# A change to a kernel

A Trainium2 kernel in raw Bass. Each change is traced through the code before it is run; then its result is given, and at the end why.

## The inputs

From the reference program:

~~~python
D_MODEL = 1024
BATCH = 1
SEQ = 512
DEPTH = 2
CTX_LEN = 256
GRID_W = 64
HEAD_DIM = 64
N_MIXERS = 4
GROUP_WIDTH = D_MODEL // N_MIXERS
GROUP_HEADS = GROUP_WIDTH // HEAD_DIM
Q_BLOCK = 128
MLA_NOPE = HEAD_DIM
MLA_ROPE = HEAD_DIM // 2
MLA_V = HEAD_DIM
MLA_KV_RANK = D_MODEL // 8
SWA_KV_HEADS = GROUP_HEADS // 2
SWA_WINDOW = 128
SWA_BLOCK = 128
NA_KH = 8
NA_KW = 16
NA_QB_W = 16
NA_KB_W = NA_QB_W + NA_KW
RET_CHUNK = 128
PEER_HEADS = 8
PEER_NKEYS = 128
PEER_EXPERTS = PEER_NKEYS * PEER_NKEYS
PEER_TOPK = 16
PEER_DKEY = 256
PEER_TOKEN_BLOCK = 128
ADA_CHUNKS = 6
ROPE_BASE = 10000.0
EPS = 1e-6
NEG_INF = -1e30
IN_SPLITS = (
    GROUP_HEADS * (MLA_NOPE + MLA_ROPE),
    MLA_KV_RANK,
    MLA_ROPE,
    GROUP_HEADS * HEAD_DIM,
    SWA_KV_HEADS * HEAD_DIM,
    SWA_KV_HEADS * HEAD_DIM,
    GROUP_WIDTH,
    GROUP_WIDTH,
    GROUP_WIDTH,
    GROUP_WIDTH,
    GROUP_WIDTH,
    GROUP_WIDTH,
    GROUP_WIDTH,
    GROUP_WIDTH,
)
def setup_inputs(seed: int = 0) -> dict:
    key = jax.random.key(seed)
    ks = jax.random.split(key, 26)
    f32 = jnp.float32
    L, D, H = DEPTH, D_MODEL, GROUP_HEADS
    nrm = lambda k, shape, s: jax.random.normal(k, shape, f32) * s
    gain = lambda k, shape: 1.0 + 0.02 * jax.random.normal(k, shape, f32)
    decay0 = jnp.asarray(np.log(2.0 ** (5 + np.arange(H)) - 1.0), f32)
    return {
        "x": nrm(ks[0], (BATCH, SEQ, D), 1.0),
        "c": nrm(ks[1], (BATCH, D), 1.0),
        "ctx": nrm(ks[2], (BATCH, CTX_LEN, D), 1.0),
        "c_ctx": nrm(ks[3], (D,), 1.0),
        "ada_w": nrm(ks[4], (L, D, ADA_CHUNKS * D), 0.5 * D ** -0.5),
        "ada_b": nrm(ks[5], (L, ADA_CHUNKS * D), 0.01),
        "norm_mix_g": gain(ks[6], (L, D)),
        "w_in": nrm(ks[7], (L, D, IN_WIDTH), D ** -0.5),
        "mla_kv_norm_g": gain(ks[8], (L, MLA_KV_RANK)),
        "mla_w_ukv": nrm(ks[9], (L, MLA_KV_RANK, H * (MLA_NOPE + MLA_V)), MLA_KV_RANK ** -0.5),
        "swa_sink": nrm(ks[10], (L, H), 0.5),
        "na_rpb": nrm(ks[11], (L, H, 2 * NA_KH - 1, 2 * NA_KW - 1), 0.1),
        "ret_decay_f": decay0 + nrm(ks[12], (L, H), 0.1),
        "ret_decay_b": decay0 + nrm(ks[13], (L, H), 0.1),
        "ret_gn_f": gain(ks[14], (L, GROUP_WIDTH)),
        "ret_gn_b": gain(ks[15], (L, GROUP_WIDTH)),
        "mix_beta": gain(ks[16], (L, D)),
        "w_out": nrm(ks[17], (L, D, D), D ** -0.5),
        "norm_ffn_g": gain(ks[18], (L, D)),
        "peer_wq": nrm(ks[19], (L, D, PEER_HEADS * PEER_DKEY), D ** -0.5),
        "peer_k1": nrm(ks[20], (L, PEER_NKEYS, PEER_DKEY // 2), (PEER_DKEY // 2) ** -0.5),
        "peer_k2": nrm(ks[21], (L, PEER_NKEYS, PEER_DKEY // 2), (PEER_DKEY // 2) ** -0.5),
        "peer_u": nrm(ks[22], (L, PEER_EXPERTS, D), D ** -0.5),
        "peer_v": nrm(ks[23], (L, PEER_EXPERTS, D), 0.5),
        "final_norm_g": gain(ks[24], (D,)),
    }
def setup_inputs(seed=0):
    import zlib
    import numpy as np
    out = dict(_drawn_inputs(seed))
    spreads = {}
    factors = {'ada_b': 2.798,
     'norm_mix_g': 4.054,
     'mla_kv_norm_g': 8.0,
     'swa_sink': 8.0,
     'na_rpb': 8.0,
     'ret_gn_f': 7.492,
     'ret_gn_b': 7.307,
     'mix_beta': 5.813,
     'norm_ffn_g': 24.704,
     'final_norm_g': 8.216}
    for name, (base, spread) in spreads.items():
        noise = np.random.default_rng([zlib.crc32(name.encode()), seed]).standard_normal(out[name].shape)
        drawn = base * np.exp(spread * noise) if base else spread * noise
        out[name] = jnp.asarray(drawn.astype(out[name].dtype))
    for name, factor in factors.items():
        out[name] = (out[name] * factor).astype(out[name].dtype)
    return out
~~~

## The kernel

This version passes the check below. Parts that the changes do not touch are left out, as marked.

~~~python
from contextlib import ExitStack
import numpy as np
import concourse.bass as bass
from concourse import mybir
F32 = mybir.dt.float32
U32 = mybir.dt.uint32
ALU = mybir.AluOpType
ACT = mybir.ActivationFunctionType
AX = mybir.AxisListType.X
P = 128
D = 1024
KD = D // P
LAYERS = 2
NCTX, NLAT = 256, 512
TILES = (NCTX + NLAT) // P
CT = NCTX // P
TOK = NCTX + NLAT
# ... lines 18 to 26 left out
CH = 512
GROUP_K = 4
WRING = 3
# ... lines 30 to 32 left out
MOD_ORDER = ("mla", "swa", "na")
MOD_PAIRS = {"mla": (0, 1, 3, 4, 6, 7, 9, 10), "swa": (0, 2, 4, 6, 8, 10), "na": (0, 2, 4, 6, 8, 10)}
MOD_KINDS = {"mla": (0, MOD_FIRST, 8), "swa": (1, 0, 6), "na": (1, 6, 6)}
MOD_MOST = 8
MOD_WIDE = 2 * (MOD_MOST - 1)
PH, NKEYS, TOPK = 8, 128, 16
SLOTS = PH * TOPK
# ... lines 40 to 44 left out
HEADS_UPFRONT = 2
# ... lines 46 to 51 left out
AHEAD_TILES = TILES - 1
# ... lines 53 to 55 left out
UVRING = 9
DGRING = 8
BATCH = 2
# ... lines 59 to 123 left out
def first_layer_counts():
    c = {}
    for value, names in (
# ... lines 127 to 148 left out
        (2 * HEADS_UPFRONT + len(AHEAD), "nq nqe"),
        (2 * HEADS_UPFRONT, "ns nse"),
    ):
        for name in names.split():
            c[name] = value
    return c
def ring_at(layer, i, s):
    n = SLOTS * (i + TILES * layer) + s
    return n % UVRING, 16 * (n // UVRING + 1), (n - UVRING) // BATCH + 1
def groups(layer):
    tiles = list(range((0, CT)[layer], TILES))
    return tiles[:FIRST_GROUP[layer]], tiles[FIRST_GROUP[layer]:]
def query_done(n_, j):
    if n_:
        return next(q for q in range(REST_PAIRS) if KD * 2 * PH * (q + 1) // REST_PAIRS >= KD * (j + 1))
    return (KD * (j + 1) - 1 - 2 * KD * HEADS_UPFRONT) // BLOCKS_A_PAIR
# ... lines 165 to 178 left out
def rows_early(layer):
    return 3 if groups(layer)[1] else TILES - CT
# ... lines 181 to 183 left out
def nb_(which, layer):
    return 2 * TILES * layer + TILES * which
def width(spans):
    return sum(w for _, w in spans)
def build(nc, a, out):
    ctx = ExitStack()
    with ctx:
# ... lines 191 to 193 left out
        def S(name):
            if name not in sems:
                sems[name] = ctx.enter_context(nc.semaphore(name))
            return sems[name]
        xs = sb("xs", [P, TILES, D])
        hT = sb("hT", [P, KD, TOK])
        yT = sb("yT", [P, KD, TOK])
        wring = sb("wring", [P, WRING, GROUP_K, CH])
        ident = sb("ident", [P, P])
# ... lines 203 to 214 left out
        stat = sb("stat", [P, 4, 8])
        att = sb("att", [P, 6, 32])
        X_WORDS = 101 * 256
        X = sb("X", [P, X_WORDS])
        ps = ctx.enter_context(nc.psum_tensor("ps", [P, 8, 512], F32))
        def view(at, shape, dt=None):
            n = int(np.prod(shape))
            assert at + n <= X_WORDS, (at, shape)
            v = X[:, at:at + n]
            if dt is not None:
                v = v.bitcast(dt)
            if len(shape) == 2:
                v = v.rearrange("p (a b) -> p a b", b=shape[1])
            elif len(shape) == 3:
                v = v.rearrange("p (a b c) -> p a b c", b=shape[1], c=shape[2])
            elif len(shape) == 4:
                v = v.rearrange("p (a b c d) -> p a b c d", b=shape[1], c=shape[2], d=shape[3])
            return v
        K = 256
# ... lines 234 to 244 left out
        ckvT = view(63 * K, [TOK]); kr_cols = ckvT[0:32, :]; ckv = view(66 * K, [TILES, P])
        rq = view(0, [2, TOK]); rk = view(6 * K, [2, TOK]); rkr = view(12 * K, [TILES, GW])
        rv = view(18 * K, [TILES, GW]); gate = view(24 * K, [TILES, 2 * GW])
        qd = view(42 * K, [2, 2, TOK]); dt_ = view(54 * K, [2, HEADS, P]); rtab = view(58 * K, [4, P])
# ... lines 249 to 255 stand in the diff
        krrow = view(69 * K, [TILES, MLA_QK])
        rsm = sb("rsm", [P, 64])
        uvr = view(0, [UVRING, 2 * D])
        qTb = view(72 * K, [2, NLAT]); stage = view(76 * K, [2, NLAT])
        nrow = view(72 * K, [2, D]); spill = view(72 * K, [2, CH])
        scn = view(80 * K, [2, 2, NKEYS])
        tk = view(82 * K, [2, NKEYS]); cand = view(83 * K, [TOPK, TOPK]); cand2 = view(84 * K, [TOPK * TOPK])
        oh = view(85 * K, [TOPK, TOPK]); v12 = view(86 * K, [2, TOPK]); i12 = view(86 * K + 32, [2, TOPK], U32)
        i12f = view(86 * K + 64, [2, TOPK]); pos = view(86 * K + 96, [TOPK], U32); pab = view(86 * K + 112, [2, TOPK], U32)
# ... lines 265 to 274 stand in the diff
        gstage = small[:, 2 * SLOTS:3 * SLOTS]; istage = small[:, 3 * SLOTS:4 * SLOTS].bitcast(U32)
        top = small[:, 4 * SLOTS:5 * SLOTS].rearrange("p (h k) -> p h k", k=TOPK)
        gx = small[:, 5 * SLOTS:7 * SLOTS].rearrange("p (a b) -> p a b", b=SLOTS)
        istage_2 = small[:, 7 * SLOTS:8 * SLOTS].bitcast(U32)
        istages = (istage, istage_2)
        def by_columns(g):
            return wring[:, g % WRING, :, :].rearrange("p a b -> p (a b)").rearrange("p (k n) -> p k n", n=CH // 2)
        counts = first_layer_counts()
        def B(name, layer):
            return counts[name] if layer else 0
        scores_d = nc.dram_tensor("scores", (TILES, P, 2 * PH, NKEYS), F32, kind="Internal").ap()
        ahead_d = nc.dram_tensor("ahead", (len(AHEAD), P, CH), F32, kind="Internal").ap()
        mods = nc.dram_tensor("mods", (LAYERS, 2, 6 * D), F32, kind="Internal").ap()
        block = ctx.enter_context(nc.Block())
        LAST = LAYERS - 1
        first_out = [0, CT]
        @block.sync
        def _(sp):
            sp.dma_start(cE, a["c"]).then_inc(S("c_in"), 16)
            done, halves = [], [0]
            def send(L, w, col, name, count, split):
                for half in range(2):
                    g = len(done)
                    if g >= WRING:
                        sp.wait_ge(S(done[g - WRING][0]), done[g - WRING][1])
                    w3 = w.rearrange("(k p) n -> p k n", p=P)
                    if split:
                        sp.dma_start(wring[:, g % WRING, :, :], w3[:, half * GROUP_K:(half + 1) * GROUP_K, col:col + CH]).then_inc(S(f"w{g % WRING}"), 16)
                    else:
                        c0 = col + half * CH // 2
                        sp.dma_start(by_columns(g), w3[:, :, c0:c0 + CH // 2]).then_inc(S(f"w{g % WRING}"), 16)
                    if split and half == 0:
                        halves[0] += 1
                        done.append(("w_half", halves[0]))
                    elif split:
                        done.append((name, B(name, L) + count))
                    else:
                        done.append((name, B(name, L) + count - (0 if half else 2)))
# ... lines 313 to 315 left out
            sp.dma_start(xs[:, CT:TILES, :], a["x"].rearrange("(t p) d -> p t d", p=P)).then_inc(S("in"), 16)
            sp.dma_start(swam[:, :, :], a["c_swa"].rearrange("p (a b) -> p a b", b=P)).then_inc(S("in"), 16)
            sp.dma_start(ptab[:, :], a["c_pos"]).then_inc(S("in"), 16)
            sp.dma_start(rope16[:, :, :, :, :].rearrange("p a b c d -> p (a b c d)"), a["c_rope16"]).then_inc(S("in"), 16)
            sp.dma_start(rope32[:, :, :, :, :].rearrange("p a b c d -> p (a b c d)"), a["c_rope32"]).then_inc(S("in"), 16)
            sp.dma_start(iota[:, :], a["c_iota"]).then_inc(S("in"), 16)
            for c in range(1, MOD_FIRST):
                send(0, a["ada_w"][0], c * CH, "mpp", c + 1, True)
            for L in range(LAYERS):
                made = TILES - first_out[L]
                stream = [(a["w_in"][L], col, name, count, split) for col, name, count, split in (
                    (C_QCKV, "c0", TILES, True), (C_SWA, "c1", TILES, True), (C_NAQK, "c2", 4, False),
                    (C_NAV_RQ, "c3", 4, False), (C_RKV, "c4", len(made_late(L)), True), (C_GATE, "c5", made if L == 0 else 1, True))]
                after = {}
# ... lines 330 to 337 stand in the diff
                        send(*m)
                    if L and i == 3:
                        sp.wait_ge(S("sd0"), B("sd0", L))
                        sp.wait_ge(S("sd1"), B("sd1", L))
                        sp.wait_ge(S("a_o"), att_base("na", L) // 2)
                        for dst, n0, n1, c0, c1 in ((rkr[:, 0:AHEAD_TILES, :], 0, AHEAD_TILES, 0, GW),
                                                    (rv[:, 0:AHEAD_TILES, :], 0, AHEAD_TILES, GW, 2 * GW),
# ... lines 345 to 350 stand in the diff
                    send(L, a["w_in"][L + 1], C_RKV, "nq", 2 * HEADS_UPFRONT + AHEAD_TILES, True)
                    send(L, a["w_in"][L + 1], C_GATE, "nq", 2 * HEADS_UPFRONT + len(AHEAD), True)
            for t in range(TILES - CT):
                sp.wait_ge(S("fin"), t + 1)
                sp.dma_start(out[t * P:(t + 1) * P, :], xs[:, CT + t, :]).then_inc(S("out"), 16)
            sp.wait_ge(S("out"), 16 * (TILES - CT))
        @block.tensor
        def _(pe):
            wg = [0]
            def take(n=2):
                g = wg[0]
                for i in range(n):
                    pe.wait_ge(S(f"w{(g + i) % WRING}"), 16 * ((g + i) // WRING + 1))
                wg[0] += n
                return g
            def wsl(g, k, c0, c1):
                return wring[:, (g + k // GROUP_K) % WRING, k % GROUP_K, c0:c1]
            def rows_chunk(L, tiles, ready, between=None, ctx_from=0, free=None):
                for half in range(2):
                    g = take(1)
                    order = [(i, kk) for kk in range(GROUP_K) for i in range(len(tiles))]
                    if half:
                        order.sort()
                    for i, kk in order:
                        k, t = half * GROUP_K + kk, tiles[i]
                        if k == 0 and free:
                            free(t)
                        c0 = ctx_from if L == LAST and t < CT else 0
                        m = pe.matmul(ps[:, t, c0:CH], hT_or_y[0][:, k, t * P:(t + 1) * P],
                                      wring[:, g % WRING, kk, c0:CH], start=(k == 0), stop=(k == KD - 1))
                        if k == KD - 1 and t != tiles[-1]:
                            m.then_inc(ready, 1)
                    if half == 0:
                        m.then_inc(S("w_half"), 1)
                        if between:
                            between()
                m.then_inc(ready, 1)
            hT_or_y = [hT]
            for L in range(LAYERS):
# ... lines 390 to 417 left out
                def late_parts(kind, i):
# ... lines 419 to 421 left out
                    at = MOD_WIDE - 2 * i
# ... lines 423 to 519 left out
                def attention(kind):
                    ab = att_base(kind, L)
                    items = attention_items(kind, L)
                    N = len(items)
# ... lines 524 to 532 left out
                    def scores(i):
# ... lines 534 to 538 left out
                        at = 0
                        for first, w in spans:
                            done = 0
# ... lines 542 to 664 left out
                for i in range(n + 1):
# ... lines 666 to 674 left out
                    if i >= 1:
# ... lines 676 to 688 left out
                        m.then_inc(S("ro"), 1)
                    if i >= 4:
                        turn_out(i - 4)
                pe.wait_ge(S("oc"), B("oc", L) + n)
                def last_outputs():
# ... lines 694 to 740 stand in the diff
                def query(group, n_, j, k):
                    c0, N, at = group[0] * P, len(group) * P, later_cols(n_, j)
                    if k == 0:
# ... lines 744 to 751 left out
                    if k == KD - 1:
                        m.then_inc(S("fq"), 1)
# ... lines 754 to 834 left out
        def _(act):
# ... lines 836 to 844 left out
            for L in range(LAYERS):
# ... lines 846 to 848 left out
                if L:
                    act.wait_ge(S("layer"), L)
                def load_bias(c):
                    act.dma_start(adab[0:1, c % 2, :], a["ada_b"][0:1, c * CH:(c + 1) * CH]).then_inc(S(f"ab{c % 2}"), 16)
                def load_late_bias(kind):
                    M, c, n_ = MOD_KINDS[kind]
                    act.dma_start(mod_late[1][0:n_, :], a["ada_b"][M:M + 1, c * CH:(c + n_) * CH].rearrange("o (c n) -> (o c) n", n=CH)).then_inc(S("ab0"), 16)
                def head_rows(c):
                    act.wait_ge(S("mpp"), c + 1)
                    if c >= 2:
                        act.wait_ge(S("mps"), c - 1)
                        load_bias(c)
                    nc.scalar.activation(mrow[:, c % 2, :], ps[:, 6 + c % 2, :], ACT.Copy).then_inc(S("mpc"), 1)
# ... lines 862 to 868 stand in the diff
                    M, c, n_ = MOD_KINDS[kind]
                    act.wait_ge(S("mpp"), B("mpp", M) + c + n_)
                    if b:
                        act.wait_ge(S("bst"), 32 * b)
                    nc.scalar.activation(mod_late[0], ps[:, 6, :], ACT.Copy).then_inc(S("bpc"), 1)
                def late_out(kind):
                    b = MOD_ORDER.index(kind)
                    M, c, n_ = MOD_KINDS[kind]
                    act.wait_ge(S("bps"), b + 1)
                    if b + 1 < len(MOD_ORDER):
                        load_late_bias(MOD_ORDER[b + 1])
                    nc.scalar.activation(mod_late[0][0:2 * MOD_MOST, :], ps[0:2 * MOD_MOST, 6, :], ACT.Copy).then_inc(S("brow"), 1)
# ... lines 881 to 909 stand in the diff
                    act.wait_ge(S("in"), 16 * 7)
                    squares(0, range(TILES))
                    head_rows(2)
                    head_shift(1)
                    head_rows(3)
                def norm(tag, tiles):
                    for i, t in list(enumerate(tiles))[AHEAD_TILES if L else 0:]:
                        act.wait_ge(S("n_ht"), nb_(tag, L) + i + 1)
                        b = 2 * (i % 2)
                        nc.scalar.activation(hT[:, :, t * P:(t + 1) * P],
                                             ps[:, b:b + 2, :].rearrange("p a (k q) -> p (a k) q", q=P), ACT.Copy).then_inc(S("n_hT"), 1)
# ... lines 921 to 970 left out
                def attention(kind):
                    ab = att_base(kind, L)
                    items = attention_items(kind, L)
                    N = len(items)
# ... lines 975 to 1065 left out
                if L < LAST:
                    act.wait_ge(S("bst"), 32 * len(MOD_ORDER))
                for j in range(len(tiles) + 4):
                    if j < len(tiles):
                        act.wait_ge(S("oc"), B("oc", L) + j + 1)
                        if j:
                            act.wait_ge(S("gv"), B("gv", L) + j)
                        nc.scalar.activation(osq, on[:, j % 3, :], ACT.Square).then_inc(S("osq"), 1)
                    if 1 <= j <= len(tiles):
                        act.wait_ge(S("gv"), B("gv", L) + j)
                        nc.scalar.activation(rsm[:, 20:28], rsm[:, 12:20], ACT.Sqrt, scale=1.0 / HD, bias=eps[:, 0:1]).then_inc(S("gr"), 1)
                    if j >= 4:
                        q, t = j - 4, tiles[j - 4]
                        act.wait_ge(S("ryt"), B("ryt", L) + q + 1)
# ... lines 1080 to 1089 stand in the diff
                    nc.scalar.activation(hT[:, :, t * P:(t + 1) * P], ps[:, b:b + 2, :].rearrange("p a (k q) -> p (a k) q", q=P), ACT.Copy).then_inc(S("n_hT"), 1)
                def first_query_out(j):
# ... lines 1092 to 1098 stand in the diff
                    act.wait_ge(S("fq"), B("fq", L) + 2 * PH * n_ + j + 1)
                    if n_ or j >= 2:
                        act.wait_ge(S("fs"), B("fs", L) + 2 * PH * n_ + j - 1)
                    nc.scalar.activation(qTb[:, j % 2, at:N], ps[:, 4 + j % 2, at:N], ACT.Copy).then_inc(S("fqe"), 1)
# ... lines 1103 to 1114 left out
                        act.wait_ge(S(f"istg{before % 2}"), B(f"istg{before % 2}", L) + PH * (before // 2) + hb + 1)
                    act.dma_start(scn[:, h % 2, :, :], scores_d[i + lo, :, 2 * h:2 * h + 2, :]).then_inc(S(f"sl{h % 2}"), 16)
                def exp_head(i, h):
# ... lines 1118 to 1129 stand in the diff
                query_out(first, 0, 2)
                query_out(first, 0, 3)
                for i in range(rows_early(L), len(tiles)):
                    row_out(i)
                exp_head(0, 1)
                if L < LAST:
                    act.wait_ge(S("bst"), 32 * len(MOD_ORDER))
                def load_gate(s):
                    act.dma_start(gtab, mods[L, s:s + 1, 5 * D:6 * D].partition_broadcast(P).rearrange("a b (c d) -> a (b c) d", d=NCTX)).then_inc(S("gt2"), 16)
# ... lines 1139 to 1155 left out
                def expert_gelus(i, ahead):
                    with_rest = rest and i == len(first) - 1
                    for q in range(SLOTS // BATCH):
# ... lines 1159 to 1185 left out
                            act.wait_ge(S("xf"), B("xf", L) + i)
                            for t in range(CT, TILES - 1):
                                last_squares(t)
# ... lines 1189 to 1195 stand in the diff
                                    act.wait_ge(S("n_sq"), nb_(0, L + 1) + t + 1)
                                if q == NEXT_TABLES_AT + 1 + AHEAD_TILES:
                                    nc.scalar.activation(stat[:, 1, t:t + 1], stat[:, 0, t:t + 1], ACT.Sqrt, scale=1.0 / D, bias=eps[:, 0:1]).then_inc(S("n_rt"), 1)
                                if q == next_norm_at(t) + 3:
                                    act.wait_ge(S("n_ht"), nb_(0, L + 1) + t + 1)
                                    b = 4 + 2 * (t % 2)
                                    nc.scalar.activation(hT[:, :, t * P:(t + 1) * P], ps[:, b:b + 2, :].rearrange("p a (k q) -> p (a k) q", q=P), ACT.Copy).then_inc(S("n_hT"), 1)
# ... lines 1203 to 1205 left out
                    act.wait_ge(S("em"), B("em", L) + (SLOTS // BATCH) * (i + 1))
# ... lines 1207 to 1213 left out
        def _(v):
# ... lines 1215 to 1233 left out
            m.then_inc(S("silu"), 1)
            v.wait_ge(S("n_tab"), 16)
            for c in (2, 3):
# ... lines 1237 to 1243 stand in the diff
                v.wait_ge(S("frt"), t - CT + 1)
                link(v.reciprocal(stat[:, 2, t:t + 1], stat[:, 1, t:t + 1]))
                x4 = xs[:, t, :].rearrange("p (a b) -> p a b", b=NCTX)
                v.scalar_tensor_tensor(x4, x4, stat[:, 2, t:t + 1], final_gain, ALU.mult, ALU.mult).then_inc(S("fin"), 1)
            for L in range(LAYERS):
                n = f"_{L}"
                lo = first_out[L]
# ... lines 1251 to 1263 stand in the diff
                        v.wait_ge(S("n_rt"), nb_(tag, L) + i + 1)
# ... lines 1265 to 1272 stand in the diff
                def rope(x1, x2, cos, sin, tmp):
                    v.tensor_tensor(tmp[0], x1, cos, ALU.mult)
                    v.tensor_tensor(tmp[1], x2, sin, ALU.mult)
# ... lines 1276 to 1279 left out
                v.wait_ge(S("n_hT"), nb_(0, L) + TILES)
# ... lines 1281 to 1312 left out
                def attention(kind):
                    ab = att_base(kind, L)
                    items = attention_items(kind, L)
                    N = len(items)
# ... lines 1317 to 1395 left out
                for j in range(n + 3):
# ... lines 1397 to 1417 left out
                    if j >= 3:
# ... lines 1419 to 1424 left out
                        v.tensor_tensor(o, o, rsm[:, 28:36].unsqueeze(2).to_broadcast([P, 8, HD]), ALU.mult).then_inc(S("rm"), 1)
                    if 2 <= j <= n + 1:
                        q = j - 2
# ... lines 1428 to 1448 stand in the diff
                    link.then_max(m)
                    for w in halves:
# ... lines 1451 to 1492 left out
                def scores_in(group, n_, j):
                    N, at = len(group) * P, later_cols(n_, j)
# ... lines 1495 to 1498 left out
                def first_scores_in(j):
                    v.wait_ge(S("ns"), B("ns", L) + j + 1)
                    v.tensor_copy(scn[:, j // 2, j % 2, :], ps[:, 6 + j % 2, 0:P]).then_inc(S("nse"), 1)
                def staged(w):
                    return stage[:, w, 0:P]
                if L < LAST:
                    v.wait_ge(S("bst"), 32 * len(MOD_ORDER))
                v.wait_ge(S("kn"), B("kn", L) + HEADS)
                link(v.tensor_tensor(ident2, ident[:, 0:HD], ident[:, HD:P], ALU.add))
                for h in range(HEADS_UPFRONT):
                    first_scores_in(2 * h)
                    first_scores_in(2 * h + 1)
                    v.wait_ge(S("nse"), B("nse", L) + 2 * h + 2)
# ... lines 1512 to 1519 stand in the diff
                    v.wait_ge(S("em"), B("em", L) + NQ * (i + 1))
                    gj = gjunk.rearrange("p (a b) -> p a b", b=CH)
                    v.tensor_copy(gj[0:HD], ps[0:HD, 0:2, :])
                    v.tensor_copy(gj[HD:P], ps[HD:P, 2:4, :]).then_inc(S("evac"), 1)
                def accumulate(i):
# ... lines 1525 to 1529 left out
                    g4 = gjunk.rearrange("p (a b) -> p a b", b=NCTX)
                    v.tensor_tensor(g4, g4, gtab, ALU.mult).then_inc(S("xa"), 1)
                    v.wait_ge(S("xa"), B("xa", L) + i + 1)
# ... lines 1533 to 1547 stand in the diff
                    for q in range(NQ):
# ... lines 1549 to 1555 stand in the diff
                        s_ = q * BATCH
                        both = slice(s_, s_ + BATCH)
                        v.wait_ge(S("gel"), B("gel", L) + SLOTS * i + s_ + BATCH)
                        v.tensor_tensor(adot[:, both], agel[:, both], gstage[:, both], ALU.mult).then_inc(S("wt"), 1)
# ... lines 1560 to 1562 left out
                        v.tensor_tensor(dgs[:, s_ % DGRING:s_ % DGRING + BATCH, :], ident2.unsqueeze(1).to_broadcast([P, BATCH, HD]),
                                        adot[:, both].unsqueeze(2).to_broadcast([P, BATCH, HD]), ALU.mult).then_inc(S("dg"), 1)
# ... lines 1565 to 1613 left out
                v.sem_inc(S("layer"), 1)
            last_norm(TILES - 1)
        @block.gpsimd
        def _(g):
            for L in range(LAYERS):
# ... lines 1619 to 1655 left out
                for i in range(TILES - lo):
                    g.wait_ge(S("c5e"), B("c5e", L) + i + 1)
                    g.tensor_tensor(gate[:, i + lo, :], gate[:, i + lo, :], gn, ALU.mult).then_inc(S("c5d"), 1)
                g.wait_ge(S("c5d"), B("c5d", L) + TILES - lo)
                for i in range(TILES - lo):
                    o = on[:, i % 3, :]
                    g.wait_ge(S("rm"), B("rm", L) + i + 1)
                    g.tensor_tensor(o, o, gate[:, i + lo, :], ALU.mult).then_inc(S("rg"), 1)
                    g.wait_ge(S("rg"), B("rg", L) + i + 1)
                    g.tensor_tensor(o[:, 0:GW], o[:, 0:GW], o[:, GW:2 * GW], ALU.add).then_inc(S("ry"), 1)
                def gathers(i):
                    for s in range(SLOTS):
                        if s % TOPK == 0:
# ... lines 1669 to 1676 stand in the diff
                            g.sem_inc(S("asked"), 1)
                        g.indirect_dma_start(uvr[:, slot, :], None, a["uv"],
                                             bass.IndirectOffsetOnAxis(ap=istages[i % 2][:, s:s + 1], axis=0)).then_inc(S(f"uv{slot}"), 16)
# ... lines 1680 to 1684 left out
    L = LAYERS
# ... lines 1686 to 1718 left out
~~~

## The check

Each version is built for the chip and then run in the instruction-level simulator with its race detector on. The run must end, and the outputs must be finite and agree with the reference within bounds. A version can fail by a data race, a semaphore race, a deadlock, NaN or inf, wrong values, a read of memory that it has not written, or a refusal by the build. The simulator fills memory that was never written with NaN and refuses most reads of bytes that still belong to an earlier tile.

## Change 1, to the kernel above

~~~diff
--- before.py
+++ after.py
@@ -249,7 +249,8 @@
         st = view(60 * K, [TILES, 4, P]); qdt = view(72 * K, [2, 2, P])
         kd = view(75 * K, [TILES, 2, GW]); pfb = view(75 * K, [2, 2, HEADS * P])
         on = view(87 * K, [3, 2 * GW]); osq = view(93 * K, [2 * GW]); gn = view(40 * K, [2 * GW])
-        gates = view(0, [2, D]); hrow = view(62 * K, [2, D]); junk = view(70 * K, [D])
+        gates = view(44 * K, [2, D]); hrow = view(62 * K, [2, D]); junk = view(70 * K, [D]); out_junk = view(24 * K, [D])
+        orow = view(40 * K, [2, CH]); late_half = view(64 * K, [GROUP_K, CH])
         mrow = view(87 * K, [2, CH]); adab = view(91 * K, [2, CH])
         ptab = sb("ptab", [P, 2 * P + 8])
         pick_wide = view(84 * K, [2, P]); ones_wide = view(85 * K, [P])
@@ -265,10 +266,23 @@
         pabf = view(86 * K + 144, [2, TOPK]); sel = view(86 * K + 176, [2, TOPK]); gs = view(86 * K + 208, [2, PH])
         mod_late = (yT[:, 6, 0:CH], yT[:, 7, 0:CH])
         h2 = yT[:, :, :].rearrange("p a b -> p (a b)").rearrange("p (t d) -> p t d", d=D)
-        norm_tables = ((h2[:, 0:4, :], h2[:, 4, :]), (view(44 * K, [4, D]), view(16 * K, [D])))
+        mix_rows, mix_gain = h2[:, 0:4, :], h2[:, 4, :]
+        ctx_rows, lat_rows, ffn_gain = view(52 * K, [2, D]), (view(95 * K, [D]), view(60 * K, [D])), view(20 * K, [D])
         small = view(87 * K, [D]); gjunk = view(91 * K, [D])
         ident2 = wukv[:, 0:HD]
         dgs = view(99 * K, [DGRING, HD]); gtab = view(95 * K, [4, NCTX]); final_gain = hT[:, 0:4, 0:NCTX]
+        def table(tag, s, w):
+            if tag == 0:
+                return mix_rows[:, 2 * s + w, :]
+            return lat_rows[w] if s else ctx_rows[:, w, :]
+        def table_gain(tag):
+            return ffn_gain if tag else mix_gain
+        def ffn_row(i, t):
+            return h2[:, t, :] if i else gjunk
+        def out_order(tiles):
+            return [(0, tiles[0]), (1, tiles[0])] + [(c, t) for c in range(2) for t in tiles[1:]]
+        def out_done(L, tiles, c, t):
+            return B("op", L) + out_order(tiles).index((c, t)) + 1
         def dg(rows, s):
             return dgs[rows, s % DGRING, :]
         adot = small[:, 0:SLOTS]; agel = small[:, SLOTS:2 * SLOTS]
@@ -330,8 +344,6 @@
                 if L < LAST:
                     mod = [(M, a["ada_w"][M], c * CH, "mpp", c + 1, True) for M, c in MOD_LATE]
                     after = {1: mod[0:14], 3: mod[14:20]}
-                stream += [(a["w_out"][L], c * CH, "op", (c + 1) * made, True) for c in range(2)]
-                stream += [(a["peer_wq"][L], c * CH, "fq", 4 * (c + 1), False) for c in range(4)]
                 for i, chunk in enumerate(stream):
                     send(L, *chunk)
                     for m in after.get(i, ()):
@@ -345,6 +357,27 @@
                                                     (gate[:, CT:AHEAD_TILES, :], AHEAD_TILES, len(AHEAD), 0, 2 * GW)):
                             sp.dma_start(dst, ahead_d[n0:n1, :, c0:c1].rearrange("t p n -> p t n")).then_inc(S("gt"), 16)
                 lo = first_out[L]
+                w3 = a["w_out"][L].rearrange("(k p) n -> p k n", p=P)
+                for c, half in ((0, 0), (0, 1), (1, 0)):
+                    g = len(done)
+                    sp.wait_ge(S(done[g - WRING][0]), done[g - WRING][1])
+                    sp.dma_start(wring[:, g % WRING, :, :], w3[:, half * GROUP_K:(half + 1) * GROUP_K, c * CH:(c + 1) * CH]).then_inc(S(f"w{g % WRING}"), 16)
+                    if half == 0:
+                        halves[0] += 1
+                        done.append(("w_half", halves[0]))
+                    else:
+                        done.append(("op", B("op", L) + made + 1))
+                sp.wait_ge(S("ro"), B("ro", L) + made)
+                sp.dma_start(late_half, w3[:, GROUP_K:KD, CH:2 * CH]).then_inc(S("w_late"), 16)
+                sp.wait_ge(S("bst"), 32 * len(MOD_ORDER))
+                for s in range(2):
+                    sp.dma_start(gates[:, s, :], mods[L, s:s + 1, 2 * D:3 * D].partition_broadcast(P).rearrange("a b c -> a (b c)")).then_inc(S("gt"), 16)
+                for s in range(2):
+                    for w, c in ((0, 4), (1, 3)):
+                        sp.dma_start(table(1, s, w), mods[L, s:s + 1, c * D:(c + 1) * D].partition_broadcast(P).rearrange("a b c -> a (b c)")).then_inc(S("n_tab"), 16)
+                sp.dma_start(ffn_gain, a["norm_ffn_g"][L:L + 1, :].partition_broadcast(P).rearrange("a b c -> a (b c)")).then_inc(S("n_tab"), 16)
+                for c in range(4):
+                    send(L, a["peer_wq"][L], c * CH, "fq", 4 * (c + 1), False)
                 for c in range(4 if groups(L)[1] else 0):
                     send(L, a["peer_wq"][L], c * CH, "fq", 2 * PH + 4 * (c + 1), False)
                 if L < LAST:
@@ -694,47 +727,75 @@
                     for j in range(n - 3, n):
                         turn_out(j)
                     pe.wait_ge(S("rye"), B("rye", L) + n)
-                hT_or_y[0] = yT
-                rows_chunk(L, tiles, S("op"), last_outputs)
-                rows_chunk(L, tiles, S("op"), free=lambda t: pe.wait_ge(S("og"), B("og", L) + t - lo + 1))
-                hT_or_y[0] = hT
                 first, rest = groups(L)
                 early = rows_early(L)
+                others = tiles[1:]
+                outs = [take(1)]
+                def out_product(t, c, k, bank):
+                    w = wring[:, outs[2 * c + k // GROUP_K] % WRING, k % GROUP_K, :] if 2 * c + k // GROUP_K < 3 else late_half[:, k % GROUP_K, :]
+                    return pe.matmul(ps[:, bank, :], yT[:, k, t * P:(t + 1) * P], w, start=(k == 0), stop=(k == KD - 1))
+                def out_first_half(c):
+                    for k in range(GROUP_K):
+                        for t in others:
+                            if k == 0 and c:
+                                pe.wait_ge(S("og"), out_done(L, tiles, 0, t))
+                            if k == 0 and c == 0 and t == tiles[-1]:
+                                pe.wait_ge(S("og"), out_done(L, tiles, 1, lo))
+                            m = out_product(t, c, k, t)
+                    m.then_inc(S("w_half"), 1)
+                def out_second_half(c):
+                    for t in others:
+                        for k in range(GROUP_K, KD):
+                            m = out_product(t, c, k, t)
+                        m.then_inc(S("op"), 1)
+                pe.wait_ge(S("rye"), B("rye", L) + 1)
+                for c in range(2):
+                    for k in range(KD):
+                        if 2 * c + k // GROUP_K == len(outs) and k % GROUP_K == 0:
+                            if len(outs) < 3:
+                                outs.append(take(1))
+                            else:
+                                pe.wait_ge(S("w_late"), 16 * (L + 1))
+                        m = out_product(lo, c, k, tiles[-1] if c else lo)
+                    m.then_inc(S("op"), 1)
+                last_outputs()
                 def turn_row(i):
                     pe.wait_ge(S("n_h"), nb_(1, L) + i + 1)
                     if i >= 3:
                         pe.wait_ge(S("n_hT"), nb_(1, L) + i - 1)
                     b = 2 * (i % 2) if i else 6
                     for k in range(KD):
-                        m = pe.transpose(ps[:, b + k // 4, (k % 4) * P:(k % 4 + 1) * P], h2[:, tiles[i], k * P:(k + 1) * P], ident[:, :])
+                        m = pe.transpose(ps[:, b + k // 4, (k % 4) * P:(k % 4 + 1) * P], ffn_row(i, tiles[i])[:, k * P:(k + 1) * P], ident[:, :])
                     m.then_inc(S("n_ht"), 1)
                 def first_query(j):
                     if j >= 2:
-                        pe.wait_ge(S("nqe"), B("nqe", L) + j - 1)
+                        pe.wait_ge(S("nse"), B("nse", L) + j - 1)
                     for k in range(KD):
-                        m = pe.matmul(ps[:, 4 + j % 2, 0:P], by_columns(wq_early[j // 2])[:, k, j % 2 * P:(j % 2 + 1) * P],
+                        m = pe.matmul(ps[:, 6 + j % 2, 0:P], by_columns(wq_early[j // 2])[:, k, j % 2 * P:(j % 2 + 1) * P],
                                       hT[:, k, lo * P:(lo + 1) * P], start=(k == 0), stop=(k == KD - 1))
                     m.then_inc(S("nq"), 1)
                 def first_scores(j):
                     pe.wait_ge(S("nqe"), B("nqe", L) + j + 1)
-                    if j >= 2:
-                        pe.wait_ge(S("nse"), B("nse", L) + j - 1)
                     pe.matmul(ps[:, 6 + j % 2, 0:P], qTb[:, j % 2, 0:P], keysT[:, j % 2, :], start=True, stop=True).then_inc(S("ns"), 1)
+                out_first_half(0)
                 turn_row(0)
-                pe.wait_ge(S("og"), B("og", L) + 2 * len(tiles))
+                out_second_half(0)
                 wq_early = [take(1)]
                 pe.wait_ge(S("n_hT"), nb_(1, L) + 1)
                 first_query(0)
                 first_query(1)
                 first_scores(0)
                 first_scores(1)
-                for i in range(1, early):
-                    turn_row(i)
+                out_first_half(1)
                 wq_early.append(take(1))
                 first_query(2)
                 first_query(3)
                 first_scores(2)
                 first_scores(3)
+                out_second_half(1)
+                pe.wait_ge(S("og"), B("og", L) + 2 * len(tiles))
+                for i in range(1, early):
+                    turn_row(i)
                 pe.wait_ge(S("n_hT"), nb_(1, L) + early)
                 pe.wait_ge(S("nqe"), B("nqe", L) + 2 * HEADS_UPFRONT)
                 wq = [None]
@@ -862,7 +923,7 @@
                 def head_shift(c):
                     act.wait_ge(S("mps"), c + 1)
                     for s in range(2):
-                        m = nc.scalar.activation(norm_tables[0][0][:, 2 * s + 1, c * CH:(c + 1) * CH], ps[:, 2 * (c % 2) + s, :], ACT.Copy)
+                        m = nc.scalar.activation(table(0, s, 1)[:, c * CH:(c + 1) * CH], ps[:, 2 * (c % 2) + s, :], ACT.Copy)
                     m.then_inc(S("mtab"), 1)
                 def late_rows(kind):
                     b = MOD_ORDER.index(kind)
@@ -881,29 +942,30 @@
                     act.wait_ge(S("brow"), b + 1)
                     for s in range(2):
                         act.dma_start(mods[M, s, c * CH:(c + n_) * CH].rearrange("(c n) -> c n", n=CH), mod_late[0][MOD_MOST * s:MOD_MOST * s + n_, :]).then_inc(S("bst"), 16)
-                def squares(tag, tiles):
+                def squares(tag, tiles, some=slice(None)):
                     act.wait_ge(S("silu"), 1)
                     if L and not tag:
                         act.wait_ge(S("sd0"), B("sd0", L))
                         act.wait_ge(S("sd1"), B("sd1", L))
-                    for i, t in list(enumerate(tiles))[AHEAD_TILES if L and not tag else 0:]:
+                    for i, t in list(enumerate(tiles))[slice(AHEAD_TILES, None) if L and not tag else some]:
                         if tag:
-                            act.wait_ge(S("xo"), B("xo", L) + len(tiles) + i + 1)
-                        nc.scalar.activation(junk, xs[:, t, :], ACT.Square, accum_out=stat[:, 0, t:t + 1]).then_inc(S("n_sq"), 1)
+                            act.wait_ge(S("xo"), out_done(L, tiles, 1, t))
+                        to = junk
+                        if tag:
+                            to = out_junk if t == lo else ps[:, 6:8, :].rearrange("p a b -> p (a b)")
+                        nc.scalar.activation(to, xs[:, t, :], ACT.Square, accum_out=stat[:, 0, t:t + 1]).then_inc(S("n_sq"), 1)
                         act.wait_ge(S("n_sq"), nb_(tag, L) + i + 1)
                         nc.scalar.activation(stat[:, 1, t:t + 1], stat[:, 0, t:t + 1], ACT.Sqrt, scale=1.0 / D, bias=eps[:, 0:1]).then_inc(S("n_rt"), 1)
-                def load_tables(M, tag):
+                def load_tables(M):
                     act.wait_ge(S("bst"), 32 * (3 if M else 1))
-                    tabs, gain = norm_tables[tag]
                     for s in range(2):
-                        for w, c in ((0, 3 * tag + 1), (1, 3 * tag)):
-                            act.dma_start(tabs[:, 2 * s + w, :], mods[M, s:s + 1, c * D:(c + 1) * D].partition_broadcast(P).rearrange("a b c -> a (b c)")).then_inc(S("n_tab"), 16)
-                    g = a["norm_ffn_g"] if tag else a["norm_mix_g"]
-                    act.dma_start(gain, g[M:M + 1, :].partition_broadcast(P).rearrange("a b c -> a (b c)")).then_inc(S("n_tab"), 16)
+                        for w, c in ((0, 1), (1, 0)):
+                            act.dma_start(table(0, s, w), mods[M, s:s + 1, c * D:(c + 1) * D].partition_broadcast(P).rearrange("a b c -> a (b c)")).then_inc(S("n_tab"), 16)
+                    act.dma_start(mix_gain, a["norm_mix_g"][M:M + 1, :].partition_broadcast(P).rearrange("a b c -> a (b c)")).then_inc(S("n_tab"), 16)
                 if L == 0:
                     load_bias(0)
                     load_bias(1)
-                    act.dma_start(norm_tables[0][1], a["norm_mix_g"][0:1, :].partition_broadcast(P).rearrange("a b c -> a (b c)")).then_inc(S("n_tab"), 16)
+                    act.dma_start(mix_gain, a["norm_mix_g"][0:1, :].partition_broadcast(P).rearrange("a b c -> a (b c)")).then_inc(S("n_tab"), 16)
                     head_rows(0)
                     head_rows(1)
                     head_shift(0)
@@ -1080,10 +1142,7 @@
                         for b in range(2):
                             m = nc.scalar.activation(yT[:, 6 + b, t * P:(t + 1) * P], ps[:, 6 + q % 2, b * P:(b + 1) * P], ACT.Copy, scale=beta[:, 6 + b:7 + b])
                         m.then_inc(S("rye"), 1)
-                for s in range(2):
-                    act.dma_start(gates[:, s, :], mods[L, s:s + 1, 2 * D:3 * D].partition_broadcast(P).rearrange("a b c -> a (b c)")).then_inc(S("gt"), 16)
-                load_tables(L, 1)
-                squares(1, tiles)
+                squares(1, tiles, slice(0, 1))
                 def row_out(i):
                     t, b = tiles[i], 2 * (i % 2) if i else 6
                     act.wait_ge(S("n_ht"), nb_(1, L) + i + 1)
@@ -1092,7 +1151,7 @@
                     act.wait_ge(S("nq"), B("nq", L) + j + 1)
                     if j >= 2:
                         act.wait_ge(S("ns"), B("ns", L) + j - 1)
-                    nc.scalar.activation(qTb[:, j % 2, 0:P], ps[:, 4 + j % 2, 0:P], ACT.Copy).then_inc(S("nqe"), 1)
+                    nc.scalar.activation(qTb[:, j % 2, 0:P], ps[:, 6 + j % 2, 0:P], ACT.Copy).then_inc(S("nqe"), 1)
                 first, rest = groups(L)
                 def query_out(group, n_, j):
                     N, at = len(group) * P, later_cols(n_, j)
@@ -1118,12 +1177,12 @@
                     act.wait_ge(S("gx"), B("gx", L) + PH * i + h + 1)
                     nc.scalar.activation(gx[:, 1, h * TOPK:(h + 1) * TOPK], gx[:, 0, h * TOPK:(h + 1) * TOPK], ACT.Exp).then_inc(S("ge"), 1)
                 row_out(0)
-                first_query_out(0)
-                first_query_out(1)
+                for j in range(2 * HEADS_UPFRONT):
+                    first_query_out(j)
+                act.wait_ge(S("nse"), B("nse", L) + 2 * HEADS_UPFRONT)
+                squares(1, tiles, slice(1, None))
                 for i in range(1, rows_early(L)):
                     row_out(i)
-                first_query_out(2)
-                first_query_out(3)
                 query_out(first, 0, 0)
                 query_out(first, 0, 1)
                 exp_head(0, 0)
@@ -1189,7 +1248,7 @@
                         if not ahead and L < LAST:
                             if q == NEXT_TABLES_AT:
                                 act.wait_ge(S("xf"), B("xf", L) + i)
-                                load_tables(L + 1, 0)
+                                load_tables(L + 1)
                             for t in range(AHEAD_TILES):
                                 if q == NEXT_TABLES_AT + 1 + t:
                                     nc.scalar.activation(ps[:, 4:6, :].rearrange("p a b -> p (a b)"), xs[:, t, :], ACT.Square, accum_out=stat[:, 0, t:t + 1]).then_inc(S("n_sq"), 1)
@@ -1237,7 +1296,7 @@
                 v.wait_ge(S("mps"), c + 1)
                 for s in range(2):
                     at = slice((c - 2) * CH, (c - 1) * CH)
-                    m = v.scalar_tensor_tensor(norm_tables[0][0][:, 2 * s, at], ps[:, 2 * (c % 2) + s, :], 1.0, norm_tables[0][1][:, at], ALU.add, ALU.mult)
+                    m = v.scalar_tensor_tensor(table(0, s, 0)[:, at], ps[:, 2 * (c % 2) + s, :], 1.0, mix_gain[:, at], ALU.add, ALU.mult)
             v.wait_ge(S("mtab"), 2)
             m.then_inc(S("n_scale"), 1)
             def last_norm(t):
@@ -1251,13 +1310,11 @@
                 tiles = list(range(lo, TILES))
                 def scale_tables(M, tag):
                     v.wait_ge(S("n_tab"), 16 * 5 * (2 * M + tag) + 16)
-                    tabs, gain = norm_tables[tag]
                     for s in range(2):
-                        m = v.scalar_tensor_tensor(tabs[:, 2 * s, :], tabs[:, 2 * s, :], 1.0, gain, ALU.add, ALU.mult)
+                        m = v.scalar_tensor_tensor(table(tag, s, 0), table(tag, s, 0), 1.0, table_gain(tag), ALU.add, ALU.mult)
                     m.then_inc(S("n_scale"), 1)
                 def norm(tag, tiles, rows, free, some=None):
                     v.wait_ge(S("n_scale"), 2 * L + tag + 1)
-                    tabs, gain = norm_tables[tag]
                     for i, t in list(enumerate(tiles))[some or slice(None)]:
                         s = 0 if t < CT else 1
                         r = rows(i, t)
@@ -1265,8 +1322,8 @@
                         link(v.reciprocal(stat[:, 2, t:t + 1], stat[:, 1, t:t + 1]))
                         if free and i >= 2:
                             v.wait_ge(S("n_ht"), nb_(tag, L) + i - 1)
-                        link(v.scalar_tensor_tensor(r, xs[:, t, :], stat[:, 2, t:t + 1], tabs[:, 2 * s, :], ALU.mult, ALU.mult))
-                        v.tensor_tensor(r, r, tabs[:, 2 * s + 1, :], ALU.add).then_inc(S("n_h"), 1)
+                        link(v.scalar_tensor_tensor(r, xs[:, t, :], stat[:, 2, t:t + 1], table(tag, s, 0), ALU.mult, ALU.mult))
+                        v.tensor_tensor(r, r, table(tag, s, 1), ALU.add).then_inc(S("n_h"), 1)
                 if L == 0:
                     v.wait_ge(S("in"), 16 * 7)
                 norm(0, range(TILES), lambda i, t: hrow[:, i % 2, :], True, slice(AHEAD_TILES if L else 0, TILES))
@@ -1428,21 +1485,21 @@
                         v.wait_ge(S("osq"), B("osq", L) + q + 1)
                         v.reduce_sum(rsm[:, 12:20], osq.rearrange("p (g e) -> p g e", e=HD), AX).then_inc(S("gv"), 1)
                 scale_tables(L, 1)
-                under = 3 - lo
                 v.wait_ge(S("gt"), B("gt", L) + 32 + (16 * 3 if L else 0))
-                for c in range(2):
-                    for i, t in enumerate(tiles):
-                        v.wait_ge(S("op"), B("op", L) + c * len(tiles) + i + 1)
-                        s = 0 if t < CT else 1
-                        q = c * len(tiles) + i
-                        v.tensor_tensor(hrow[:, q % 2, 0:CH], ps[:, t, :], gates[:, s, c * CH:(c + 1) * CH], ALU.mult).then_inc(S("og"), 1)
-                        v.wait_ge(S("og"), B("og", L) + q + 1)
-                        v.tensor_tensor(xs[:, t, c * CH:(c + 1) * CH], xs[:, t, c * CH:(c + 1) * CH], hrow[:, q % 2, 0:CH], ALU.add).then_inc(S("xo"), 1)
-                        if c and 1 <= i <= under:
-                            v.wait_ge(S("xo"), B("xo", L) + len(tiles) + i)
-                            norm(1, tiles, lambda i, t: h2[:, t, :], False, slice(i - 1, i))
-                v.wait_ge(S("xo"), B("xo", L) + 2 * len(tiles))
-                norm(1, tiles, lambda i, t: h2[:, t, :], False, slice(under, rows_early(L)))
+                order = out_order(tiles)
+                def residual(c, t):
+                    q, s = order.index((c, t)), 0 if t < CT else 1
+                    v.wait_ge(S("op"), B("op", L) + q + 1)
+                    v.tensor_tensor(orow[:, q % 2, :], ps[:, tiles[-1] if (c, t) == (1, lo) else t, :], gates[:, s, c * CH:(c + 1) * CH], ALU.mult).then_inc(S("og"), 1)
+                    v.wait_ge(S("og"), B("og", L) + q + 1)
+                    v.tensor_tensor(xs[:, t, c * CH:(c + 1) * CH], xs[:, t, c * CH:(c + 1) * CH], orow[:, q % 2, :], ALU.add).then_inc(S("xo"), 1)
+                residual(0, lo)
+                residual(1, lo)
+                v.wait_ge(S("ryt"), B("ryt", L) + n)
+                v.wait_ge(S("gv"), B("gv", L) + n)
+                norm(1, tiles, ffn_row, False, slice(0, 1))
+                for t in tiles[1:]:
+                    residual(0, t)
                 def choose_keys(scores, halves):
                     for w in halves:
                         m = v.max(v12[:, w, 0:8], scores(w))
@@ -1512,8 +1569,10 @@
                     choose_keys(lambda w: scn[:, h, w, :], (0, 1))
                     indices(0, h)
                     head_gates_out(h)
-                    if h == 0:
-                        norm(1, tiles, lambda i, t: h2[:, t, :], False, slice(rows_early(L), len(tiles)))
+                for t in tiles[1:]:
+                    residual(1, t)
+                v.wait_ge(S("xo"), B("xo", L) + 2 * len(tiles))
+                norm(1, tiles, ffn_row, False, slice(1, len(tiles)))
                 head_gates_in(0, 0)
                 NQ = SLOTS // BATCH
                 def evacuate(i):
@@ -1533,15 +1592,15 @@
                     v.tensor_tensor(xs[:, t, :], xs[:, t, :], gjunk, ALU.add).then_inc(S("xf"), 1)
                     v.wait_ge(S("xf"), B("xf", L) + i + 1)
                 def next_norm(t):
-                    tabs, s = norm_tables[0][0], 0 if t < CT else 1
+                    s = 0 if t < CT else 1
                     r = nrow[:, t % 2, :]
                     v.wait_ge(S("n_scale"), 2 * (L + 1) + 1)
                     v.wait_ge(S("n_rt"), nb_(0, L + 1) + t + 1)
                     link(v.reciprocal(stat[:, 2, t:t + 1], stat[:, 1, t:t + 1]))
                     if t >= 2:
                         v.wait_ge(S("n_ht"), nb_(0, L + 1) + t - 1)
-                    link(v.scalar_tensor_tensor(r, xs[:, t, :], stat[:, 2, t:t + 1], tabs[:, 2 * s, :], ALU.mult, ALU.mult))
-                    v.tensor_tensor(r, r, tabs[:, 2 * s + 1, :], ALU.add).then_inc(S("n_h"), 1)
+                    link(v.scalar_tensor_tensor(r, xs[:, t, :], stat[:, 2, t:t + 1], table(0, s, 0), ALU.mult, ALU.mult))
+                    v.tensor_tensor(r, r, table(0, s, 1), ALU.add).then_inc(S("n_h"), 1)
                 def tile_body(i, s, ahead, last_one=False):
                     t = i + lo
                     with_rest = rest and i == len(first) - 1
@@ -1549,7 +1608,7 @@
                         for s_ in range(q * BATCH, (q + 1) * BATCH):
                             slot, landed, _ = ring_at(L, i, s_)
                             v.wait_ge(S(f"uv{slot}"), landed)
-                            v.tensor_tensor_reduce(uvr[:, slot, 0:D], h2[:, t, :], uvr[:, slot, 0:D], 1.0, 0.0, ALU.mult, ALU.add,
+                            v.tensor_tensor_reduce(uvr[:, slot, 0:D], ffn_row(i, t), uvr[:, slot, 0:D], 1.0, 0.0, ALU.mult, ALU.add,
                                                    adot[:, s_:s_ + 1]).then_inc(S("dot"), 1)
                         if i and q == 0:
                             evacuate(i - 1)
@@ -1669,8 +1728,8 @@
                             g.wait_ge(S(f"istg{i % 2}"), B(f"istg{i % 2}", L) + PH * (i // 2) + s // TOPK + 1)
                             g.sem_inc(S("asked"), 1)
                         slot, _, used = ring_at(L, i, s)
-                        if L < LAST and i == 0 and s == 5:
-                            g.wait_ge(S("n_h"), nb_(1, L) + TILES)
+                        if i == 0 and s == 5:
+                            g.wait_ge(S("n_h"), nb_(1, L) + TILES - lo)
                             g.sem_inc(S("asked"), 1)
                         if i or s >= UVRING:
                             g.wait_ge(S("em"), used)
~~~

### Trace

1. Hunks in order.
 - Views: `gates` moves from 0 to 44K, `out_junk` 24K, `orow` 40K, `late_half` 64K.
 - Norm tables: `ctx_rows` 52K, `lat_rows` 95K and 60K, `ffn_gain` 20K. `ffn_row(0)` is `gjunk` (91K). `out_order` gives a new order for `op`/`og`/`xo`.
 - SP: three `w_out` halves go by ring, the fourth goes to `late_half` on `w_late`; the gate and table loads move to SP.
 - PE: the first tile's two column halves come first, the others are interleaved with `turn_row(0)` and the early queries, now in banks 6 and 7.
 - ACT: `squares` is split, with outputs in `out_junk` or banks 6:8; `load_tables` loses its tag; query copies move to banks 6 and 7.
 - DVE: `residual(c, t)`; row 0 is normed early, rows 1 and on after the upfront heads.
 - GpSimd: the `n_h` wait at `s == 5` now holds in both layers, with count `TILES - lo`.

2. Map of X in units of K = 256 words. `gates` is 2*1024 words, 44..52. `orow` 40..44, `ctx_rows` 52..60, `lat_rows[1]` 60..64, `lat_rows[0]` 95..99, `ffn_gain` 20..24, `late_half` 64..72, `out_junk` 24..28. `uvr` slot n is 8n..8n+8, to 72. `dgs` starts at 99. These new views do not overlap one another, and all end within 101K.

3. Does `late_half` land on live data? It covers part of `st` (60..72), which the retention outputs read. SP has `sp.wait_ge(S("ro"), B("ro", L) + made)` first, and `ro` is incremented by PE once per tile. `gates` and `ctx_rows` on `qd` and `dt_`, and `ffn_gain` on `rv`, sit behind the same wait. The output matmuls themselves are left out, so that `ro` follows their last reads is not visible in full, but nothing printed opposes it.

4. Weight ring, layer 0, made = 6. SP's `done` entries are `w_half`, `op` at made+1 = 7, and `w_half`. PE increments `op` twice for the first tile, then five times in `out_second_half(0)`: 7. `w_half` rises in `out_first_half(0)` and `(1)`, two as SP counts. The early query halves reuse the slots of outs[0] and outs[1]; outs[0]'s last read carries the first `w_half`, outs[1]'s the `op` of 7. At c=1, k=4, `len(outs)` is 3, so PE waits for `w_late`. SP sends that after `ro`, already complete. No cycle.

5. PSUM in layer 0. Tile 0 uses banks 0 and 5; the others use 1..5. Bank 5 is rewritten only after `out_done(L, tiles, 1, lo)` = 2. Second-column products wait for `og` of their own first column. `turn_row(0)` uses 6 and 7; `first_query(0)` waits for the copy, `nb_(1, L) + 1`. `first_scores(j)` reuses the bank after `nqe`, and `first_query(2)` waits for `nse` of the score in its bank. ACT's squares into 6:8 follow `nse` = 4. `turn_row(1)` takes banks 2 and 3 after `og` reaches 12. Each bank handover has a wait.

6. The first row's buffer: `gjunk` 91..95 overlaps `on[2]` and `osq`. DVE waits for `ryt` = n and `gv` = n before the norm, so PE has read `on` and DVE has reduced `osq`. `out_junk` overlaps the gate rows of tiles 0 and 1, but ACT has by then copied every turned output, which follows GpSimd's multiplies. Tile 0's dots finish on DVE before `evacuate(0)` is issued at i = 1. The same-queue write after those reads comes behind `evacuate`'s wait for `em`, which PE raises after its wait for `dg`, and DVE raises `dg` after the dots.

7. Do gathers land on what the moved norm still needs? The new DVE order is: heads 0 and 1 (`indices(0, h)`), then `residual(1, t)` for tiles[1:], then `norm(..., slice(1, len(tiles)))`. GpSimd at i = 0, s = 0 waits for `istg0` at base + 1, which head 0's indices satisfy. The `em` wait is skipped for i = 0 and s < 9. The `n_h` wait comes only at s == 5. So gathers s = 0..4 may start while `residual(1, ...)` and the late norm are still to run.

8. Layer 0: `ring_at(0, 0, s)` gives slot s, so the five early gathers fill 0..40. Within that are `ffn_gain` (20..24), read for the last time in `scale_tables`, and `out_junk`, whose writer precedes row 0's norm. Slot 5 and up hold `orow`, `gates` and tables, and wait for `n_h` = base + 6. Layer 0 is ordered.

9. Layer 1: n = 128*(0 + 6*1) + s = 768 + s, and 768 = 9*85 + 3, so s = 0..4 take slots 3, 4, 5, 6, 7. Slot 5 (s = 2) is 40..48 and holds all of `orow`. Slot 6 (s = 3) is 48..56 and holds `gates[:, 1, 512:1024]` at 50..52. Slot 7 (s = 4) is 56..64 and holds `lat_rows[1]`, the shift table for latent rows. None of the three reaches the wait at s == 5.

10. Is another order present? Before the change, DVE did the residuals and, with `rows_early(1)` at least 3, the first norms before the head indices; if layer 1 has no rest group, that count is 4 and all rows come first. Now `residual(1, 3)`, `(1, 4)` and `(1, 5)` write and read `orow`, read `gates`, and then three norms read `lat_rows[1]`, all after the `istg0` increment. DVE's own order does not hold back GpSimd's DMA. The gather body prints its waits: `istg`, `n_h` at s == 5, and `em` for reused slots. The lines after it (the tail of the GpSimd block) are left out, but a wait placed before the calls would have to be for `n_h` or `xo` to close this, and the wait at s == 5 would then be needless.

11. Timing on any schedule: after head 0 DVE still has head 1's key choice and waits on PE for `op` of column 1, while gathers for s = 2..4 need only the issue. The DMA writes of slots 5 to 7 and the DVE accesses have no semaphore between them. A landed gather in 50..52 would also corrupt the gate values, and one in 60..64 the shift table; the values would be wrong too, though the unordered access is met first.

12. Rest: `n_h` at s == 5 cannot block, since the DVE norms need no gather. `n_tab` reaches its thresholds with five loads each from ACT and SP, and the next mix load follows `xf`, past the ffn scaling. The new compute operands are SBUF or PSUM on ACT, DVE and PE only.

13. Weighing: ring handover, PSUM banks and layer 0's gathers close. Layer 1's slot offset of 3 places gathers s = 2, 3, 4 on `orow`, `gates` and `lat_rows[1]` ahead of the `n_h` wait, on every schedule without an order. Forecast: the race detector reports a data race in layer 1 between the indirect DMA into `uvr` and DVE's residual or norm accesses.

Verdict before the run: it fails with a data race (chance of passing: 7 in 100).

### Result

The version failed with a data race.

~~~text
RaceCondition: Single-core race (core 0)
READ(X) without proper synchronization with prior op WRITE(X) that updates uv6 to 1376, but this READ only waited on uv6 >= 1360. The prior op is SDMA packets on SWDGE queue 0 (qPoolDynamic) engines 0,1,2,3,4,5,6,7,8,9,10,11,12,13,14,15 (#795 on engine 0).
Prior Instruction I-33383 :  PL DMACopy out=[dt.float32@X_set+12288:[[25856, 128], [1, 2048]]] in=[dt.float32@in_uv_dram_set:[[2048, 32768], [1, 2048]], dt.uint32@X_set+22659:[[25856, 128], [1, 1]], R[Pool_last_index_33381]] queue=qPoolDynamic mode=Copy oob_is_err=True cce_op=AluOpType.bypass single_packet=False ant_dge_precooked=False  update:S[uv6]+=16
Current Instruction I-24670 : DVE TensorTensor wait:S[op]>=18 out=[dt.float32@X_set+10752:[[25856, 128], [1, 512]]] in=[dt.float32@ps_set+1536:[[4096, 128], [1, 512]], dt.float32@X_set+12800:[[25856, 128], [1, 512]]] op=AluOpType.mult  update:S[og]++1
~~~

## Why change 1 failed

Another version passed the same check. Against the failing version:

~~~diff
--- before.py
+++ after.py
@@ -153,8 +153,10 @@
             c[name] = value
     return c
 def ring_at(layer, i, s):
-    n = SLOTS * (i + TILES * layer) + s
-    return n % UVRING, 16 * (n // UVRING + 1), (n - UVRING) // BATCH + 1
+    m, earlier = SLOTS * i + s, SLOTS * TILES * layer
+    slot = m % UVRING
+    landed = (earlier + UVRING - 1 - slot) // UVRING + m // UVRING + 1
+    return slot, 16 * landed, earlier // BATCH + (m - UVRING) // BATCH + 1
 def groups(layer):
     tiles = list(range((0, CT)[layer], TILES))
     return tiles[:FIRST_GROUP[layer]], tiles[FIRST_GROUP[layer]:]
~~~

In layer 1 the first gathers land on memory that the moved residuals still read. The old `ring_at` counts on from layer 0: n = 128·6 + s = 768 + s, and 768 % 9 = 3, so s = 0..4 take slots 3..7. The wait for `n_h` stands only at `s == 5`.

The DMA is s = 3: its index word 22659 is 22656 + 3, n = 771, slot 6, X+12288, and 16·(771 // 9 + 1) = 1376. The reader is `residual(1, 3)`: layer 1's `op` base is 12, `order.index((1, 3))` is 5, hence `op` >= 18 and bank 3 (word 1536). It reads `gates[:, 1, 512:1024]` at X+12800, inside slot 6. The gather needs only head 0's `istg0`, and the change puts `residual(1, t)` after both upfront heads. DVE had waited for `uv6` only to 1360.

The repair's `slot = m % UVRING` restarts each layer at slot 0. Gathers 0..4 then end at 40K words (K = 256), where `orow` starts, and slots 5 to 8 lie behind `n_h`. `landed` adds the earlier uses of each slot (86 for slots 0..2, 85 for the others). This is a cure. `residual` is unchanged and is protected by the slot numbers.

A chip could be harmed too, depending on timing: by the code nothing orders the DMA with DVE, and the skill's DMA page gives the completion semaphore as the ordering. Not run.

The trace in hindsight. The forecast was right. Step 9 decided it: "768 = 9*85 + 3", with "Slot 6 (s = 3)" holding `gates[:, 1, 512:1024]` at 50..52. The message shows exactly that DMA and that operand.

Step 12 is false in "n_tab reaches its thresholds with five loads each from ACT and SP". For layer 0 ACT makes one load, `mix_gain`. One plus SP's five gives 96, the threshold; layer 1's 176 and 256 follow with five more from each.

Step 10's "would then be needless" is an inference about left-out lines; the message settles that no such wait orders the pair. The step is also wrong that a wait for `xo` would close the hazard: it would order the residuals, but the later norms would still read `lat_rows[1]`, so an `n_h` wait would still be needed. Steps 3 and 7 also lean on unprinted retention and `indices` lines. The further overlaps in step 9, `orow` and `lat_rows[1]`, are not named by the message; the repaired slots remove both.

To carry over. When reads are moved past the point that releases prefetches into a shared ring, compute the ring's slots for each layer's first entries: a guard placed at a fixed entry number protects fixed addresses only if in every layer the unguarded entries ahead of it take slots that miss those addresses.
